# A change to a kernel

A Trainium2 kernel in raw Bass. Each change is traced through the code before it is run; then its result is given, and at the end why.

## The inputs

From the reference program:

~~~python
D_MODEL = 1024
BATCH = 1
SEQ = 512
DEPTH = 1
D_MIX = 2 * D_MODEL
D_CONV = D_MIX // 2
D_LRU = D_MIX - D_CONV
CONV_GROUPS = 8
LRU_HEADS = 8
LRU_HEAD_DIM = D_LRU // LRU_HEADS
CONV_KERNEL = 31
SHORT_CONV = 4
LRU_C = 8.0
D_IN = 3 * D_CONV + 2 * D_LRU
EPS = 1e-6
N_META = 16
GRID_W = 64
Q_BLOCK = 128
ROPE_THETA = 10000.0
MLA_HEADS = 4
Q_LORA = 256
KV_LORA = 128
NOPE_DIM = 128
ROPE_DIM = 64
V_DIM = 128
QK_DIM = NOPE_DIM + ROPE_DIM
GQA_HEADS = 4
GQA_KV_HEADS = 2
GQA_DIM = 128
AXIAL_HALF = GQA_DIM // 2
MLA_WIDTH = MLA_HEADS * V_DIM
GQA_WIDTH = GQA_HEADS * GQA_DIM
MIX_WIDTH = MLA_WIDTH + GQA_WIDTH
IN_SPLITS = (Q_LORA, KV_LORA, ROPE_DIM, GQA_HEADS * GQA_DIM, GQA_KV_HEADS * GQA_DIM, GQA_KV_HEADS * GQA_DIM)
IN_COLS = sum(IN_SPLITS)
IN_OFFSETS = tuple(int(o) for o in np.cumsum(IN_SPLITS)[:-1])
N_EXPERTS = 32
TOP_K = 4
D_FF = D_MODEL
SWIGLU_LIMIT = 7.0
SWIGLU_ALPHA = 1.702
RMS_EPS = 1e-6
LN_EPS = 1e-5
DEEPNORM_ALPHA = (2.0 * DEPTH) ** 0.25
def setup_inputs(seed=0):
    out = dict(first_inputs(seed))
    for name, value in second_inputs(seed + 1).items():
        if name != "x":
            out[name + "_2"] = value
    return out
def setup_inputs(seed=0):
    import zlib
    import numpy as np
    out = dict(_drawn_inputs(seed))
    spreads = {}
    factors = {'dw_b': 4.444,
     'cln_b': 6.888,
     'pw2_b': 3.803,
     'br': 8.0,
     'bi': 4.67,
     'g_q_a_2': 4.67,
     'g_q_gqa_2': 5.606,
     'g_k_gqa_2': 5.089,
     'b_router_2': 3.538,
     'b_gate_up_2': 8.0,
     'b_down_2': 6.41,
     'ln2_b_2': 2.853}
    for name, (base, spread) in spreads.items():
        noise = np.random.default_rng([zlib.crc32(name.encode()), seed]).standard_normal(out[name].shape)
        drawn = base * np.exp(spread * noise) if base else spread * noise
        out[name] = __import__('jax').numpy.asarray(drawn.astype(out[name].dtype))
    for name, factor in factors.items():
        out[name] = (out[name] * factor).astype(out[name].dtype)
    return out
~~~

## The kernel

This version passes the check below. Parts that the changes do not touch are left out, as marked.

~~~python
from contextlib import ExitStack
import math
import concourse.bass as bass
from concourse import mybir
F32 = mybir.dt.float32
F32R = mybir.dt.float32r
I32 = mybir.dt.int32
U32 = mybir.dt.uint32
ALU = mybir.AluOpType
ACT = mybir.ActivationFunctionType
AX = mybir.AxisListType
P = 128
D = 1024
KD = D // P
T = 512
TC = T // P
# ... lines 17 to 24 left out
E = 32
TOPK = 4
# ... lines 27 to 30 left out
NONE = 4096.0
ITEMS = 64
BLOCKS = E * 4
# ... lines 34 to 43 left out
for _name, _n in (("ident", P), ("ones", P), ("mean", P), ("before", P), ("iota", P), ("over_e", 96), ("over_t", 96),
                  ("dst", 16), ("part1", 1), ("tok", TC), ("eps6", 1), ("eps5", 1), ("hln2", 1), ("tiny", 1), ("one", 1)):
# ... lines 46 to 79 left out
class Steps:
    def __init__(self, eng, sem):
        self.eng, self.sem, self.n = eng, sem, 0
    def go(self, ins):
        self.n += 1
        ins.then_inc(self.sem, 1)
    def wait(self):
        self.eng.wait_ge(self.sem, self.n)
    def link(self, ins):
        self.go(ins)
        self.wait()
def program(nc, a, out, h1_dram, y_dram):
    slot_rows = nc.dram_tensor("slot_rows", (P * BLOCKS, 2), F32, kind="Internal").ap()
    slot_blocks = slot_rows.rearrange("(p b) w -> p b w", b=BLOCKS)
    with ExitStack() as ctx:
        sems = {}
        def sig(name):
            if name not in sems:
                sems[name] = ctx.enter_context(nc.semaphore(name))
            return sems[name]
        def sb(name, shape, dt=F32):
            return ctx.enter_context(nc.sbuf_tensor(name, shape, dt))
        ps = ctx.enter_context(nc.psum_tensor("ps", [P, 8, 512], F32))
# ... lines 103 to 117 left out
        with nc.sbuf_tensor("arena_head", [P, R_FROM], F32):
            with nc.sbuf_tensor("arena_r", [P, R_TO - R_FROM], F32R) as arena_r:
                pass
        FILL_AT = ARENA - 842
# ... lines 122 to 129 left out
        def cst(name, lo=0, hi=None, p=P):
            o, n = CONST[name]
            return const[0:p, o + lo:o + (n if hi is None else hi)]
# ... lines 133 to 161 left out
        fill = arena[:, FILL_AT:FILL_AT + 2 * BLOCKS].rearrange("p (b w) -> p b w", w=2)
        fill_i = arena[:, FILL_AT:FILL_AT + 2 * BLOCKS].bitcast(I32).rearrange("p (b w) -> p b w", w=2)
# ... lines 164 to 235 left out
        h1 = h
# ... lines 237 to 251 left out
        gT = m3.take(T, of=arena_r)
# ... lines 253 to 267 left out
        gates = m3.take(TC, TOPK)
        dcur = m3.take(TC, 2)
        cum3 = m3.take(E)
        oh1 = gsig[:, 0, :].rearrange("p (t n) -> p t n", t=TC)
# ... lines 272 to 297 left out
        spare, ln_shift = col("spare", 1), col("ln_shift", TC)
# ... lines 299 to 302 left out
        idx_first = sb("idx_first", [P, 2], I32)
        slot_first = sb("slot_first", [P, 2])
        idx_g, idx_s, gate_s = slots[:, 0:1].bitcast(I32), slots[:, 2:3].bitcast(I32), slots[:, 3:4]
        pair_rows = slots[:, 4:36].rearrange("p (j w) -> p j w", w=2)
        pair_rows_i = slots[:, 4:36].bitcast(I32).rearrange("p (j w) -> p j w", w=2)
        row_at = sb("row_at", [P, TC * TOPK], I32)
        bint = sb("bint", [1, ITEMS], I32)
        eint = sb("eint", [1, ITEMS], I32)
        nint = sb("nint", [1, 1], I32)
# ... lines 312 to 314 left out
        ONE = cst("one")
        IDENT = cst("ident")
# ... lines 317 to 360 left out
        def both_rows(tt, e):
            ident = cst("ident")
            return tt(eo[:], ident[:, bass.ds(e, 1)].to_broadcast([P, P]), ident[:, bass.ds(e + E, 1)].to_broadcast([P, P]),
# ... lines 364 to 422 left out
        def _(sp):
# ... lines 424 to 489 left out
            with sp.Fori(1, n_items) as i:
                e = sp.value_load(eint[0:1, bass.ds(i, 1)], min_val=0, max_val=E - 1)
                for j in range(EXPERT_TILES):
                    before = (i - 1) if j < SLOTS else i
                    wait_alone(sp, sig("lo_ready"), sp.to_reg(before * PAIRS + (LEAD + (j - SLOTS) % EXPERT_TILES + 1)))
# ... lines 495 to 497 left out
            for t in range(TC):
                sp.dma_start(ybuf[t], y_dram[t * P:(t + 1) * P, :]).then_inc(sig(f"side{t}_in"), 16)
# ... lines 500 to 507 left out
        def _(pool):
# ... lines 509 to 528 left out
            for k in range(KD):
                G.tensor_scalar(crep[:, k, :], cst("ones"), c_act[:, k:k + 1], None, ALU.mult).then_inc(sig("crep"), 1)
# ... lines 531 to 533 left out
            pool.wait_ge(sig("slots_made"), 2)
# ... lines 535 to 554 left out
            pool.dma_start(tab[:, 0:TC, :], a["tab"][0:T, :].rearrange("(t p) n -> p t n", p=P)).then_inc(sig("tab_in"), 16)
            pool.dma_start(tab[0:META, TC, :], a["tab"][T:L, :]).then_inc(sig("tab_in"), 16)
            load_rows(qk_rows[:], "g_qk", 2 * P + E, sig("rows2_in"))
            pool.wait_ge(sig("o_taken"), 8 * TC)
            pool.dma_start(wrouter, a["w_router_2"].rearrange("(k p) e -> p k e", p=P)).then_inc(sig("router_in"), 16)
            load_rows(ln_rows[:, 0, :], "ln1_g", D, sig("ln_rows_in"))
            load_rows(ln_rows[:, 1, :], "ln1_b", D, sig("ln_rows_in"))
            for q in range(2):
                pool.dma_start(bgu_raw[q * E:(q + 1) * E, :], a["b_gate_up_2"][:, :]).then_inc(sig("bgu_in"), 16)
            nc.gpsimd.memset(bgu_raw[2 * E:, :], 0.0).then_inc(sig("pads_zero"), 1)
            pool.wait_ge(sig("pads_zero"), 3)
            for q in range(3):
                pool.dma_start(bdown_raw[q * E:(q + 1) * E, :], a["b_down_2"][:, :]).then_inc(sig("bias_in"), 16)
            nc.gpsimd.memset(bdown_raw[3 * E:, :], 0.0).then_inc(sig("pads_zero"), 1)
            pool.wait_ge(sig("pads_zero"), 4)
            nc.gpsimd.memset(xe, 0.0).then_inc(sig("pads_zero"), 1)
            pool.wait_ge(sig("pads_zero"), 5)
            pool.wait_ge(sig("o_used"), 5)
            nc.gpsimd.memset(gm4[:, :, 3 * E:], 0.0).then_inc(sig("pads_zero"), 1)
            for t in range(TC):
                pool.wait_ge(sig("h1_ready"), t + 1)
# ... lines 576 to 588 stand in the diff
                                             bounds_check=last_token, oob_is_err=False).then_inc(sig("gathered"), 16)
            def store_pairs(lo, hi):
                for j in range(lo, hi):
                    nc.gpsimd.indirect_dma_start(out=slot_rows, out_offset=bass.IndirectOffsetOnAxis(row_at[:, j:j + 1], 0), in_=pair_rows[:, j, :],
                                                 in_offset=None, bounds_check=last_slot, oob_is_err=True).then_inc(sig("slots_stored"), 16)
            pool.wait_ge(sig("idx0_ready"), 1)
            gather(idx_first[:, 0:1])
            pool.wait_ge(sig("oh_ready"), 1)
            by_k = lambda x: x.rearrange("p (t k) e -> p t k e", t=TC)
            pst.link(G.tensor_tensor(by_k(mkt), by_k(mk), posm.rearrange("p t (o e) -> p t o e", o=1).to_broadcast([P, TC, TOPK, E]), ALU.mult))
            for n in (16, 8, 4, 2):
                pst.link(G.tensor_tensor(mkt[:, :, 0:n], mkt[:, :, 0:n], mkt[:, :, n:2 * n], ALU.add))
            pst.link(G.tensor_tensor(place, mkt[:, :, 0], mkt[:, :, 1], ALU.add))
            pst.link(G.tensor_scalar(over, place, float(P), None, ALU.is_ge))
            for x in (2 * P, 3 * P):
                pst.link(G.tensor_scalar(over_x, place, float(x), None, ALU.is_ge))
                pst.link(G.tensor_tensor(over, over, over_x, ALU.add))
            pst.link(G.tensor_scalar(place, place, float(BLOCKS), None, ALU.mult))
            pst.link(G.tensor_scalar(over, over, float(1 - P * BLOCKS), None, ALU.mult))
            pst.link(G.tensor_tensor(place, place, over, ALU.add))
            pst.link(G.tensor_scalar(over, if4, 4.0, None, ALU.mult))
            pst.link(G.tensor_tensor(place, place, over, ALU.add))
            pst.link(G.tensor_copy(row_at[:], place))
            pool.wait_ge(sig("slots_made"), 3)
            store_pairs(0, 2)
            pool.wait_ge(sig("idx0_ready"), 4)
            pool.wait_ge(sig("xt_ps"), 2)
            gather(idx_first[:, 1:2])
            store_pairs(2, 8)
            pool.wait_ge(sig("y_ready"), 1)
            pool.wait_ge(sig("idx0_ready"), 3)
            pool.dma_start(slot_s, slot_first[:]).then_inc(sig("slot_s_in"), 16)
            pool.wait_ge(sig("hi_used"), SPLITS + 11)
            both_rows(nc.gpsimd.tensor_tensor, 1)
            store_pairs(8, TC * TOPK)
            pool.wait_ge(sig("list_ready"), 3)
# ... lines 625 to 633 stand in the diff
                    b = pool.value_load(bint[0:1, bass.ds(item, 1)], min_val=0, max_val=BLOCKS - 1)
                    pool.dma_start(dst.rearrange("p (o w) -> p o w", o=1), slot_blocks[:, bass.ds(b, 1), :]).then_inc(signal, 16)
                wait_alone(pool, sig("xt_ps"), pool.to_reg(m * 2 + 2))
                wait_alone(pool, sig("slot_g_in"), pool.to_reg(m * 16))
                gather(idx_g)
                wait_alone(pool, sig("y_ready"), pool.to_reg(m + 1))
                scatter()
                wait_alone(pool, sig("gathered"), pool.to_reg(m * 16 + 32))
                load_slots(slot_g, m + 2, sig("slot_g_in"))
                wait_alone(pool, sig("scattered"), pool.to_reg(m * 16))
                load_slots(slot_s, m, sig("slot_s_in"))
                wait_alone(pool, sig("hi_used"), pool.to_reg(m * CHUNKS + (SPLITS + 11)))
                e = pool.value_load(eint[0:1, bass.ds(m + 1, 1)], min_val=0, max_val=E - 1)
                both_rows(nc.gpsimd.tensor_tensor, e)
            nc.gpsimd.memset(mark[:, 0:1], 0.0).then_inc(sig("rows_added"), 1)
            wait_alone(pool, sig("gathered"), n_items * 16 + 16)
            wait_alone(pool, sig("slot_g_in"), n_items * 16)
            pool.wait_ge(sig("ln_rows_in"), 64)
            for t in range(TC - 1):
                pool.wait_ge(sig("ln2_normed"), t + 1)
                nc.gpsimd.tensor_tensor(ybuf[t], ybuf[t], ln_rows[:, 1, :], ALU.add).then_inc(sig("out_ready"), 1)
        @block.tensor
        def _(pe):
# ... lines 657 to 666 left out
            def channel_mean(pe):
                pe.wait_ge(sig("gates_taken"), 16)
                for k in range(KD):
                    pe.wait_ge(sig("conv"), k + 1)
                    i = nc.tensor.matmul(ps[:, 4, :], cst("mean"), vc[:, k, :], start=(k == 0), stop=(k == KD - 1))
                i.then_inc(sig("mod_cols"), 1)
            def channel_var(pe):
                for k in range(KD):
                    pe.wait_ge(sig("v_act"), k + 1)
                    i = nc.tensor.matmul(ps[:, 5, :], cst("mean"), v_tmp[:, k, :], start=(k == 0), stop=(k == KD - 1))
# ... lines 677 to 738 left out
            def item_index(one, bank):
                for c in range(TC):
                    i = mm(ps[:, bank, 0:2], one[:, c, :], dcur[:, c, :], start=(c == 0), stop=(c == TC - 1))
                i.then_inc(sig("idx_ps"), 1)
# ... lines 743 to 745 left out
                return i
            def experts(pe):
                def running(lo, hi, lhs, cols, start, stop):
                    return mm(ps[:, 3 if lo < TC else 2, lo % TC * E:(lo % TC + hi - lo) * E], cst(lhs), cols, start=start, stop=stop)
                every = routed.rearrange("p t e -> p (t e)")
                pe.wait_ge(sig("masks"), TC)
                running(0, 3, "before", every[:, 0:3 * E], True, False)
                running(1, 3, "ones", every[:, 0:2 * E], False, False)
                running(2, 3, "ones", every[:, 0:E], False, True)
                running(3, 4, "ones", cum3, True, False)
                pe.wait_ge(sig("masks"), TC + 1)
                running(3, 4, "before", routed[:, 3, :], False, True).then_inc(sig("lists_ps"), 1)
                running(4, 5, "ones", cum3, True, False)
                running(4, 5, "ones", routed[:, 3, :], False, True).then_inc(sig("lists_ps"), 1)
                pe.wait_ge(sig("masks"), TC + 2)
                pe.wait_ge(sig("pads_zero"), 6)
                for c in range(TC):
                    i = nc.tensor.transpose(ps[:, 5, c * P:(c + 1) * P], gm4[:, c, :], IDENT)
                    if c < 2:
                        i.then_inc(sig(("hi_used", "lo_used")[c]), (SPLITS, SPLITS // 2)[c])
# ... lines 766 to 774 stand in the diff
                pe.wait_ge(sig("over_ready"), 2)
# ... lines 776 to 781 stand in the diff
                n_items = pe.value_load(nint[0:1, 0:1], min_val=E, max_val=E + 16)
                with pe.Fori(0, n_items) as i:
                    def product(c, banks, lhs, k, x_, w_, start, stop):
                        w = split[:, w_, c % SPLITS, :]
                        for q in range(2):
                            m = mm(ps[:, banks + q, :], lhs[:, x_, k, :], w[:, q * 512:(q + 1) * 512], start=start, stop=stop)
                        return m
                    def pair(p, banks, lhs, k, start, stop):
                        for n_ in range(2):
                            c = 2 * p + n_
                            pe.wait_ge(sig("hi_ready"), i * CHUNKS + (c + 1))
                            product(c, banks, lhs, k + n_, 0, 0, start and n_ == 0, False)
                            if p == 10 and n_ == 0:
                                pe.wait_ge(sig("at_lo"), i * 2 + 4)
                            product(c, banks, lhs, k + n_, 1, 0, False, False).then_inc(sig("hi_used"), 1)
                            if p == 9 and n_ == 0:
                                turns_within()
                        pe.wait_ge(sig("lo_ready"), i * PAIRS + (LEAD + p + 1))
                        product(2 * p, banks, lhs, k, 0, 1, False, False)
                        product(2 * p + 1, banks, lhs, k + 1, 0, 1, False, stop).then_inc(sig("lo_used"), 1)
                    def turns_within():
                        pe.wait_ge(sig("act_ready"), i * 2 + 2)
                        turn(actv[:, 512:1024], 6).then_inc(sig("at_ps"), 1)
                        pe.wait_ge(sig("gathered"), i * 16 + 32)
                        turn(xe[:, 0:512], 7).then_inc(sig("xt_ps"), 1)
                        turn(xe[:, 512:1024], 1).then_inc(sig("xt_ps"), 1)
                    pe.wait_ge(sig("xt_lo"), i * 2 + 2)
                    for half in range(2):
# ... lines 810 to 815 stand in the diff
                                    pe.wait_ge(sig("eo_ready"), i + 1)
                                for q in range(2):
                                    mm(ps[:, 2 * half + q, :], eo[:], bgu[:, half * D + q * 512:half * D + (q + 1) * 512], start=False, stop=False)
                            if half == 1 and p == 2:
                                pe.wait_ge(sig("act_ready"), i * 2 + 1)
                                turn(actv[:, 0:512], 6).then_inc(sig("at_ps"), 1)
                            pair(4 * half + p, 2 * half, xTs, 2 * p, p == 0, p == 3)
                    pe.wait_ge(sig("y_ready"), i + 1)
                    for p in range(4):
                        if p == 0:
                            pe.wait_ge(sig("at_lo"), i * 2 + 3)
                        if p == 2:
                            pe.wait_ge(sig("at_hi"), i * 2 + 2)
                        pair(8 + p, 4, aTs, 2 * p, p == 0, p == 3)
                def shares(t):
                    for q in range(2):
                        mm(ps[:, SUM_BANK[t] + q, :], gT[:, t * P:(t + 1) * P], bdown[:, q * 512:(q + 1) * 512], start=True, stop=False)
                def rows_so_far(t, lo, hi):
                    pe.wait_ge(sig(f"side{t}_in"), 16 * (2 * N_MOD // 4 + 1))
                    for q in range(lo, hi):
                        mm(ps[:, SUM_BANK[t] + q, :], IDENT, ybuf[t][:, q * 512:(q + 1) * 512], start=False, stop=False)
# ... lines 837 to 843 left out
                pe.wait_ge(sig("oh_ready"), 3)
# ... lines 845 to 973 left out
            def turn_h(i):
# ... lines 975 to 983 left out
                for k in range(KD):
                    dst = ps[:, b, k * META:(k + 1) * META] if t == TC else ps[:, b + k // 4, (k % 4) * P:(k % 4 + 1) * P]
                    m = nc.tensor.transpose(dst, h[0:r, t, k * P:(k + 1) * P], cst("ident", 0, r, r))
# ... lines 987 to 1008 left out
            def turn_a(o):
# ... lines 1010 to 1014 left out
                for j in range(4):
# ... lines 1016 to 1018 left out
                    i = nc.tensor.transpose(ps[:, 0, j * P:j * P + r], src, cst("ident", 0, r, r))
                i.then_inc(sig("turned_ps"), 1)
            def turn_heads(t, n_, src, bank, first):
# ... lines 1022 to 1027 left out
                for j in range(n_):
                    i = nc.tensor.transpose(ps[:, bank, j * P:j * P + r], src[0:r, j * P:(j + 1) * P], cst("ident", 0, r, r))
# ... lines 1030 to 1118 left out
            def turn_h1(t):
                pe.wait_ge(sig("h1_ready"), t + 1)
                for k in range(KD):
                    i = nc.tensor.transpose(ps[:, OUT_BANK[t] + k // 4, (k % 4) * P:(k % 4 + 1) * P], h1[:, t, k * P:(k + 1) * P], IDENT)
# ... lines 1123 to 1159 left out
        def _(act):
# ... lines 1161 to 1174 left out
            st.link(A(rep[:, 0, :], ps[:, 4, :], ACT.Ln, bias=cst("eps6")))
            A(rep[:, 1, :], rep[:, 0, :], ACT.Exp, scale=-0.5).then_inc(sig("rstd"), 1)
            def lru_act(j):
# ... lines 1178 to 1187 left out
                st.go(A(s, r, ACT.Tanh, scale=rate[:, j:j + 1]))
# ... lines 1189 to 1192 left out
                st.link(A(r, s, ACT.Ln, bias=cst("tiny")))
                A(s, s, ACT.Ln, bias=ONE).then_inc(sig("logs"), 1)
                act.wait_ge(sig("logd"), j + 1)
                A(r, r, ACT.Exp, scale=0.5, bias=cst("hln2")).then_inc(sig("mult"), 1)
# ... lines 1197 to 1261 left out
            st.link(A(rep[:, 0, :], ps[:, 5, :], ACT.Ln, bias=cst("eps6")))
# ... lines 1263 to 1305 left out
            def z_rstd(unit):
# ... lines 1307 to 1309 left out
                st.link(A(z_ln[:, c_], z_ss[:, c_], ACT.Ln, scale=1.0 / P, bias=cst("eps6")))
                A(z_ss[:, c_], z_ln[:, c_], ACT.Exp, scale=-0.5).then_inc(sig("z_rstd"), 1)
            def a_out(o):
# ... lines 1313 to 1316 left out
                if t < TC:
                    for k in range(2):
                        st.go(A(qanT[:, k, tk], ps[:, 0, k * P:(k + 1) * P], ACT.Copy, scale=ch("g_q_a", k)))
# ... lines 1320 to 1429 left out
            def o_scale(t):
# ... lines 1431 to 1434 left out
                st.link(A(o_ln[:, c_], o_ss[:, c_], ACT.Ln, scale=1.0 / 512, bias=cst("eps6")))
# ... lines 1436 to 1440 left out
            def h1_rstd(t):
                act.wait_ge(sig("ln_var"), t + 1)
                st.link(A(ln_ln[:, t:t + 1], bn_mv[:, t, 1:2], ACT.Ln, bias=cst("eps5")))
# ... lines 1444 to 1472 left out
            h1_rstd(1)
            h1_out(0)
            h1_rstd(2)
            h1_out(1)
            h1_out(2)
            h1_rstd(3)
            def gate_exp(t):
                act.wait_ge(sig("best"), t + 1)
                A(gates[:, t, :], v8[:, t, 0:TOPK], ACT.Exp, bias=nv0[:, t:t + 1], accum_out=gsum[:, t:t + 1]).then_inc(sig("gate_exp"), 1)
            for t in range(TC - 1):
                gate_exp(t)
            h1_out(3)
            gate_exp(TC - 1)
            act.wait_ge(sig("gate_exp"), TC)
            A(unused, ONE, ACT.Sigmoid)
            act.wait_ge(sig("turned_gates"), 1)
            A(gT, ps[:, 5, :], ACT.Copy).then_inc(sig("gT"), 1)
            def high(x, q, bank, signal):
                A(x[:, 0, 4 * q:4 * q + 4, :], ps[:, bank, :].rearrange("p (k n) -> p k n", k=4), ACT.Copy).then_inc(signal, 1)
            for q in range(2):
# ... lines 1493 to 1498 stand in the diff
                act.wait_ge(sig("slot_s_in"), n * 16 + 16)
                A(ysb, ps[:, 4:6, :].rearrange("p a b -> p (a b)"), ACT.Copy, scale=gate_s[:]).then_inc(sig("y_ready"), 1)
            with act.Fori(0, n_items) as i:
                def split_high(lo, hi):
                    for c in range(lo, hi):
                        if c % 2 == 0:
                            j = c // 2
                            act.wait_ge(tile_ready[j % SLOTS], i * 32 + 16 * (loads_before[j % SLOTS] + j // SLOTS + 1))
                        act.wait_ge(sig("hi_used"), i * CHUNKS + (c + 1))
                        if c % 2 == 0:
                            act.wait_ge(sig("lo_ready"), i * PAIRS + (c // 2 + 1))
                        A(split[:, 0, c % SPLITS, :], chunk(c), ACT.Copy).then_inc(sig("hi_ready"), 1)
                def sigmoid(half):
                    act.wait_ge(sig("lo_used"), i * PAIRS + (4 * (half + 1) + SPLITS // 2))
                    gu = ps[:, 2 * half:2 * half + 2, :].rearrange("p b (n o) -> p (b n) o", o=2)
                    A(glu[:, half, :], gu[:, :, 0], ACT.Relu, scale=-1.0, bias=top).then_inc(sig("glu_ready"), 1)
                    act.wait_ge(sig("glu_ready"), i * 2 + (half + 1))
                    A(gsig[:, half, :], glu[:, half, :], ACT.Sigmoid, scale=-SWALPHA, bias=sig_top).then_inc(sig("gsig_ready"), 1)
                split_high(0, 4)
                output(i)
# ... lines 1519 to 1547 left out
        def _(dve):
# ... lines 1549 to 1576 left out
            def scaled(lo, hi):
                for k in range(lo, hi):
                    st.go(V.tensor_tensor(hT[:, k, :], hT[:, k, :], rep[:, 1, :], ALU.mult))
            def channel_gain(g):
                c_ = slice(4 * g, 4 * g + 4)
                dve.wait_ge(sig("mod_cols"), g + 1)
                st.go(V.tensor_tensor(shift[:, c_], ps[:, 5 + g, 0:4], ch("mod_b", 4 * g, 4), ALU.add))
                st.link(V.tensor_tensor(gain[:, c_], ps[:, 5 + g, 4:8], ch("mod_b", 8 + 4 * g, 4), ALU.add))
                V.scalar_tensor_tensor(gain[:, c_], gain[:, c_], 1.0, ch("norm_g", 4 * g, 4), ALU.add, ALU.mult).then_inc(sig("vectors"), 1)
            def rest_of(lo, hi):
                for k in range(lo, hi):
                    dve.wait_ge(sig("hT_hi"), k + 1)
                    V.tensor_tensor(hT_low[k], hT[:, k, :], hT_hi[k], ALU.subtract).then_inc(sig("hT_low"), 1)
# ... lines 1590 to 1610 left out
            def one_tap(j, bank):
# ... lines 1612 to 1633 left out
                else:
                    st.go(i)
# ... lines 1636 to 1643 left out
            def weights_low(s):
                dve.wait_ge(sig("w_hi"), split_count(s))
                split_free(dve, s)
                c_ = slice(0, split_wide(s))
                hi, lo = split_parts(s)
                V.tensor_tensor(lo[:, c_], tile(ring_tile(s))[:, c_], hi[:, c_], ALU.subtract).then_inc(sig("w_lo"), 1)
            def lru_vec(j):
                r, ig, s, al = (lru[:, q, :] for q in range(4))
                dve.wait_ge(sig("logs"), j + 1)
                V.tensor_tensor(r, r, s, ALU.subtract).then_inc(sig("logd"), 1)
                st.link(V.tensor_tensor(ig, ig, xs[:, j % 2, :], ALU.mult))
                dve.wait_ge(sig("mult"), j + 1)
                dve.wait_ge(sig("a_ready"), j + 1)
                st.link(V.tensor_tensor(ig, ig, r, ALU.mult))
                V.tensor_tensor_scan(s, al, ig, 0.0, ALU.mult, ALU.add).then_inc(sig("scan"), 1)
                dve.wait_ge(sig("scan"), j + 1)
                if j == 4:
                    dve.wait_ge(sig("tap_added"), ADDED[KD])
                V.tensor_tensor(ylru[:, j, :], s, lsil[:, j % 2, :], ALU.mult).then_inc(sig("ylru"), 1)
            dve.wait_ge(sig("pads_zero"), 2)
            rest_of(1, 4)
# ... lines 1665 to 1672 stand in the diff
                if n < 16:
                    dve.wait_ge(sig("u_ready"), 2 * n + 2)
                    dve.wait_ge(sig("u_sig"), n + 1)
                if n < KD:
                    V.tensor_tensor(v[:, n, TAPS - 1:], ps[:, b, :], sgt[:, n % 2, :], ALU.mult).then_inc(sig("u_taken"), 1)
                    if n >= 5:
                        weights_low(n + 2 - N_IN)
                    conv_taps((13, 14, 14, 18, 18, 14, 14, 12)[n], n, n < KD - 1)
                elif n < 16:
                    j = n - 8
                    dve.wait_ge(sig("xs_begun"), j + 1)
                    if j >= 2:
                        dve.wait_ge(sig("ylru"), j - 1)
                    V.tensor_tensor(lsil[:, j % 2, :], ps[:, b + 1, :], sgt[:, n % 2, :], ALU.mult).then_inc(sig("u_taken"), 1)
                    x_ = xs[:, j % 2, :]
                    at = 0
                    for q in range(1, STAPS):
                        if q >= 2:
                            conv_taps(1)
                            dve.wait_ge(sig("dve_step"), at)
                        i = V.scalar_tensor_tensor(x_, lxb[:, j % 2, q:q + T], ch("sc_w", j * STAPS + q), x_, ALU.mult, ALU.add)
                        if q < STAPS - 1:
                            st.go(i)
# ... lines 1696 to 1702 left out
                else:
# ... lines 1704 to 1710 left out
                    if n == 19:
                        dve.wait_ge(sig("mod_cols"), 3)
                        for k in range(KD):
                            V.tensor_tensor(vc[:, k, :], vc[:, k, :], ps[:, 4, :], ALU.subtract).then_inc(sig("v_pass"), 1)
# ... lines 1715 to 1722 left out
                        for k in range(KD):
                            dve.wait_ge(sig("v_act"), 2 * KD + k + 1)
                            V.tensor_tensor(vc_lo[k], vc[:, k, :], vc_hi[k], ALU.subtract).then_inc(sig("v_pass"), 1)
# ... lines 1726 to 1728 left out
                    st.go(V.tensor_tensor(scs[:, c, :], ps[:, b, :], lsil[:, n % 2, :], ALU.mult))
# ... lines 1730 to 1732 left out
            for k in range(4, KD):
                dve.wait_ge(sig("parts_hi"), k - 3)
                V.tensor_tensor(ylru_lo[k], ylru[:, k, :], ylru_hi[k], ALU.subtract).then_inc(sig("parts"), 1)
# ... lines 1736 to 1740 left out
            for n in range(N_PW2):
# ... lines 1742 to 1744 left out
                for m in (2 * n, 2 * n + 1):
                    dve.wait_ge(sig("parts_hi"), 4 + m + 1)
                    V.tensor_tensor(scs_lo[m], scs[:, m, :], scs_hi[m], ALU.subtract).then_inc(sig("parts"), 1)
                weights_low(n + 2)
            for k in range(4):
                dve.wait_ge(sig("parts_hi"), 4 + KD + k + 1)
                V.tensor_tensor(ylru_lo[k], ylru[:, k, :], ylru_hi[k], ALU.subtract).then_inc(sig("parts"), 1)
# ... lines 1752 to 1764 left out
            for t in range(TC):
                dve.wait_ge(sig("x2"), t + 1)
                st.go(V.tensor_tensor(h_half[:, t, :], x2[:, t, 0:512], rows1[:, 0, 0:512], ALU.mult))
            st.wait()
            for t in range(TC):
                st.go(V.bn_stats(bn_part[:, t, 0:6], h_half[:, t, :]))
            for s in range(N_PW2 + 6, N_PW2 + N_OUT):
                weights_low(s)
            def norm_stats(t):
# ... lines 1774 to 1781 left out
                for q in range(1 if t < TC else 0, 2):
                    st.go(V.bn_stats(bn_part[0:r, t, 6 * q:6 * q + 6], h[0:r, t, q * 512:(q + 1) * 512]))
# ... lines 1784 to 1792 left out
            def norm_apply(i):
                t = ORDER[i]
                r = rows_of(t)
                for q in range(2):
                    c_ = slice(q * 512, (q + 1) * 512)
                    src = h_half[:, t, :] if q == 0 and t < TC else h[0:r, t, c_]
                    st.go(V.scalar_tensor_tensor(h[0:r, t, c_], src, bn_mv[0:r, t, 0:1], rows1[0:r, 1, c_], ALU.subtract, ALU.mult))
# ... lines 1800 to 1802 left out
            def h_low(i):
                t = ORDER[i]
                for q in range(2):
                    dve.wait_ge(sig("hT2"), max(2 * i + q + 1, 2))
                    V.tensor_tensor(hz[t][:, 1, 4 * q:4 * q + 4, :], turned_h(i, q), hz[t][:, 0, 4 * q:4 * q + 4, :], ALU.subtract).then_inc(sig("hT_lo"), 1)
# ... lines 1808 to 1845 left out
            def rotate(dst1, dst2, x1, x2_, cos, sin, t1, t2, signal=None):
                st.go(V.tensor_tensor(t1, x1, cos, ALU.mult))
                st.link(V.tensor_tensor(t2, x2_, sin, ALU.mult))
                st.link(V.tensor_tensor(dst1, t1, t2, ALU.subtract))
                st.go(V.tensor_tensor(t1, x1, sin, ALU.mult))
# ... lines 1851 to 1856 left out
            def rotate_a(o):
# ... lines 1858 to 1862 left out
                if t < TC:
                    st.go(V.tensor_scalar(zA[0:r, t, 0:256], zA[0:r, t, 0:256], ss[0:r, t, 0:1], None, ALU.mult))
                st.go(V.tensor_scalar(zA[0:r, t, 256:384], zA[0:r, t, 256:384], ss[0:r, t, 2:3], None, ALU.mult))
# ... lines 1866 to 1870 left out
            def rotate_heads(unit):
# ... lines 1872 to 1876 left out
                for q in range(n_):
                    st.go(V.scalar_tensor_tensor(z[0:r, t, q * P:(q + 1) * P], z[0:r, t, q * P:(q + 1) * P], ss[0:r, t, 3 + at + q:4 + at + q],
# ... lines 1879 to 1884 left out
                cc = tab[0:r, t, 64:128].rearrange("p (o a n) -> p o a n", o=1, a=2).to_broadcast([r, n_, 2, 32])
                sn = tab[0:r, t, 128:192].rearrange("p (o a n) -> p o a n", o=1, a=2).to_broadcast([r, n_, 2, 32])
# ... lines 1887 to 1898 left out
            def lo_of(low_, ps_, high_):
                V.tensor_tensor(low_, ps_, high_, ALU.subtract).then_inc(sig("qk_lo"), 1)
# ... lines 1901 to 1909 left out
            def kg_low(t):
                r = rows_of(t)
                dve.wait_ge(sig("turned"), AT_C + t + 1)
                for g in range(2):
                    i = V.tensor_tensor(kgT_lo[g][:, t * P:t * P + r], ps[:, 2 + t % 2, g * P:g * P + r], kgT[:, g, t * P:t * P + r], ALU.subtract)
# ... lines 1915 to 1921 left out
            def qp_low(t):
                dve.wait_ge(sig("qkn"), QP_DONE[t])
                for first, part in qpT[t]:
                    lower = part[ROPE:P]
                    i = V.tensor_tensor(lower, rope_ps(t, first, part)[ROPE:P], lower, ALU.subtract)
                i.then_inc(sig("qk_lo"), 1)
            def rotate_qp(t):
# ... lines 1929 to 1931 left out
                c1 = tab[:, t, 0:32].rearrange("p (o n) -> p o n", o=1).to_broadcast([P, HM, 32])
                s1 = tab[:, t, 32:64].rearrange("p (o n) -> p o n", o=1).to_broadcast([P, HM, 32])
                t1 = rope[:, 0:128].rearrange("p (h n) -> p h n", h=HM)
                t2 = rope2[:, 0:128].rearrange("p (h n) -> p h n", h=HM)
                both = lambda x: x.rearrange("p h (o n) -> p h o n", o=1).to_broadcast([P, HM, 2, 32])
                st.go(V.tensor_tensor(t1, qv[:, :, 0, :], c1, ALU.mult))
# ... lines 1938 to 1940 left out
                st.link(V.tensor_tensor(dv[:, :, :, 0, :], both(t1), both(t2), ALU.subtract))
                st.go(V.tensor_tensor(t1, qv[:, :, 0, :], s1, ALU.mult))
# ... lines 1943 to 2007 left out
            def mix_low(i):
# ... lines 2009 to 2014 left out
                V.scalar_tensor_tensor(lo[:, c_], tile(T_O + n)[:, c_], ch("g_o", 4 * (n // 2) + kk), hi[:, c_], ALU.mult, ALU.subtract).then_inc(sig("w_lo"), 1)
# ... lines 2016 to 2021 left out
            def oT_low(t):
                for q in range(2):
                    dve.wait_ge(sig("oT"), 2 * t + q + 1)
                    V.tensor_tensor(oT[t][:, 1, 4 * q:4 * q + 4, :], ps[:, TURN_BANK[t] + q, :].rearrange("p (k n) -> p k n", k=4),
                                    oT[t][:, 0, 4 * q:4 * q + 4, :], ALU.subtract).then_inc(sig("oT_lo"), 1)
# ... lines 2027 to 2046 left out
            V.tensor_tensor(bgu[E:2 * E, :], bgu_raw[E:2 * E, :], bgu[E:2 * E, :], ALU.subtract).then_inc(sig("bgu_lo"), 1)
            V.tensor_tensor(bdown[2 * E:3 * E, :], bdown_raw[2 * E:3 * E, :], bdown[2 * E:3 * E, :], ALU.subtract).then_inc(sig("bgu_lo"), 1)
            def h1_norm(t):
                dve.wait_ge(sig("o_used"), (2, 3, 4, 6)[t])
                for half in range(2):
                    c_ = slice(half * 512, (half + 1) * 512)
                    st.go(V.scalar_tensor_tensor(h1[:, t, c_], h[:, t, c_], ALPHA, ps[:, OUT_BANK[t] + half, :], ALU.mult, ALU.add))
                st.wait()
                for q in range(2):
                    st.go(V.bn_stats(bn_part[:, t, 6 * q:6 * q + 6], h1[:, t, q * 512:(q + 1) * 512]))
# ... lines 2057 to 2061 left out
                st.link(V.scalar_tensor_tensor(h1[:, t, :], h1[:, t, :], bn_mv[:, t, 0:1], ln_rows[:, 0, :], ALU.subtract, ALU.mult))
                dve.wait_ge(sig("ln_rstd"), t + 1)
                V.scalar_tensor_tensor(h1[:, t, :], h1[:, t, :], ln_rstd[:, t:t + 1], ln_rows[:, 1, :], ALU.mult, ALU.add).then_inc(sig("h1_ready"), 1)
            def spread(x, n):
                return x.rearrange("p (m o) -> p m o", o=1).to_broadcast([P, x.shape[1], n])
            def over_k(x, n):
                return x.rearrange("p (t k) e -> p t e k", t=n)
            def choose(t):
# ... lines 2070 to 2076 left out
                st.link(V.tensor_tensor(mk[:, k_, :], cst("iota", 0, E).rearrange("p (o e) -> p o e", o=1).to_broadcast([P, TOPK, E]),
                                        spread(if4[:, k_], E), ALU.is_equal))
                V.tensor_reduce(routed[:, t:t + 1, :], over_k(mk[:, k_, :], 1), AX.X, ALU.add).then_inc(sig("masks"), 1)
            def gates_of(lo, hi):
                n, k_ = hi - lo, slice(TOPK * lo, TOPK * hi)
                dve.wait_ge(sig("gate_exp"), hi)
                st.link(V.reciprocal(gsum[:, lo:hi], gsum[:, lo:hi]))
                st.link(V.scalar_tensor_tensor(gates[:, lo:hi, :], gates[:, lo:hi, :], 1.0 / ALPHA, spread(gsum[:, lo:hi], TOPK), ALU.mult, ALU.mult))
                st.link(V.tensor_tensor(mkt[:, k_, :], mk[:, k_, :], spread(gates[:, lo:hi, :].rearrange("p t k -> p (t k)"), E), ALU.mult))
                st.link(V.tensor_reduce(gmat[:, lo:hi, :], over_k(mkt[:, k_, :], n), AX.X, ALU.add))
                return V.tensor_copy(gm4[:, lo:hi, E:3 * E].rearrange("p t (o e) -> p t o e", o=2),
                                     gmat[:, lo:hi, :].rearrange("p t (o e) -> p t o e", o=1).to_broadcast([P, n, 2, E]))
            def one_hot(dst, expert):
                V.tensor_tensor(dst, cst("iota").rearrange("p (o e) -> p o e", o=1).to_broadcast([P, TC, P]),
                                posm[:, :, expert:expert + 1].to_broadcast([P, TC, P]), ALU.is_equal).then_inc(sig("oh_ready"), 1)
            def low(x, q, bank, signal):
                V.tensor_tensor(x[:, 1, 4 * q:4 * q + 4, :], ps[:, bank, :].rearrange("p (k n) -> p k n", k=4),
                                x[:, 0, 4 * q:4 * q + 4, :], ALU.subtract).then_inc(signal, 1)
            for t in range(TC - 1):
                h1_norm(t)
            dve.wait_ge(sig("o_used"), 5)
            choose(0)
            h1_norm(TC - 1)
            for t in range(1, TC - 1):
                choose(t)
            dve.wait_ge(sig("masks"), TC - 1)
            st.link(V.tensor_tensor(cum3, routed[:, 0, :], routed[:, 1, :], ALU.add))
# ... lines 2104 to 2110 stand in the diff
            st.link(V.tensor_scalar(over_b, cst("over_t"), 1.0 / P, NONE / P, ALU.mult, ALU.add))
            st.go(V.scalar_tensor_tensor(over_b, cst("over_e"), 4.0, over_b, ALU.mult, ALU.add))
            st.go(V.memset(sig_top, SWALPHA * LIMIT))
            st.go(V.tensor_copy(eint[0:1, 0:E], cst("iota", 0, E)[0:1, :]))
            st.go(V.tensor_scalar(bint[0:1, 0:E], cst("iota", 0, E)[0:1, :], 4.0, None, ALU.mult))
            V.memset(glu[:, 0, 0:1], 0.0).then_inc(sig("lin_ready"), 2)
            V.memset(glu[:, 1, 0:1], 0.0).then_inc(sig("at_lo"), 2)
            both_rows(V.tensor_tensor, 0)
            V.memset(mark[:, 1:2], 0.0).then_inc(sig("lo_ready"), LEAD)
            st.wait()
            choose(TC - 1)
            gates_of(TC - 1, TC).then_inc(sig("masks"), 1)
            dve.wait_ge(sig("masks"), TC + 2)
            st.go(V.tensor_copy(dcur[:, :, 1], gm4[:, :, 0]))
            dve.wait_ge(sig("lists_ps"), 1)
# ... lines 2126 to 2148 stand in the diff
            st.link(V.tensor_tensor(ftmp, feq, over_b, ALU.mult))
# ... lines 2150 to 2158 stand in the diff
            dve.wait_ge(sig("lin_ready"), 2)
            dve.wait_ge(sig("at_lo"), 2)
            dve.wait_ge(sig("list_ready"), 1)
            n_items = dve.value_load(nint[0:1, 0:1], min_val=E, max_val=E + 16)
            with dve.Fori(0, n_items) as i:
                def split_low(p):
                    s_ = slice(2 * p % SPLITS, 2 * p % SPLITS + 2)
                    dve.wait_ge(sig("hi_ready"), i * CHUNKS + (2 * p + 2))
                    dve.wait_ge(sig("lo_used"), i * PAIRS + (p + 1))
                    V.tensor_tensor(split[:, 1, s_, :].rearrange("p a b -> p (a b)"), chunk_pair(p),
                                    split[:, 0, s_, :].rearrange("p a b -> p (a b)"), ALU.subtract).then_inc(sig("lo_ready"), 1)
                def clip_linear(half):
                    dve.wait_ge(sig("glu_ready"), i * 2 + (half + 1))
                    gu = ps[:, 2 * half:2 * half + 2, :].rearrange("p b (n o) -> p (b n) o", o=2)
                    V.tensor_scalar(actv[:, half * 512:(half + 1) * 512], gu[:, :, 1], LIMIT, -LIMIT, ALU.min, ALU.max)
                def gate_part(half):
                    gu = ps[:, 2 * half:2 * half + 2, :].rearrange("p b (n o) -> p (b n) o", o=2)
                    dve.wait_ge(sig("gsig_ready"), i * 2 + (half + 1))
                    V.scalar_tensor_tensor(gsig[:, half, :], gu[:, :, 0], LIMIT, gsig[:, half, :], ALU.min, ALU.mult).then_inc(sig("lin_ready"), 1)
                def activation(half):
# ... lines 2179 to 2207 left out
            for t in range(TC):
                i = V.tensor_scalar(oh_last[:, t, :], cst("iota"), float(t * P), last_rows, ALU.add, ALU.is_equal)
            i.then_inc(sig("oh_ready"), 1)
            wait_alone(dve, sig("y_ready"), n_items + 1)
            V.scalar_tensor_tensor(y_last[1], ps[:, 4:6, :].rearrange("p a b -> p (a b)"), gate_s[:], y_last[0], ALU.mult, ALU.subtract).then_inc(sig("y_ready"), 1)
            def last_stats(t):
                dve.wait_ge(sig("sum_ps"), t + 1)
                for q in range(2):
                    st.go(V.bn_stats(bn_part[:, t, 6 * q:6 * q + 6], ps[:, SUM_BANK[t] + q, :]))
                st.wait()
                V.bn_aggr(bn_mv[:, t, :], bn_part[:, t, :]).then_inc(sig("ln_var"), 1)
            def last_gain(t):
                sums = ps[:, SUM_BANK[t]:SUM_BANK[t] + 2, :].rearrange("p a b -> p (a b)")
                dve.wait_ge(sig("ln_var"), TC + t + 1)
                V.scalar_tensor_tensor(ybuf[t], sums, bn_mv[:, t, 0:1], ln_rows[:, 0, :], ALU.subtract, ALU.mult).then_inc(sig("ln2_vec"), 1)
# ... lines 2223 to 2243 left out
def _constants():
# ... lines 2245 to 2251 left out
    put("ones", 1.0)
# ... lines 2253 to 2256 left out
    put("over_t", (np.tile([1, 2, 3], E) * P - NONE)[None, :])
    t, k = np.divmod(np.arange(16), TOPK)
    put("dst", k[None, :] * T + t[None, :] * P + p[:, None] - NONE)
    put("part1", p[:, None] + 1)
    put("tok", np.arange(TC)[None, :] * P + p[:, None])
# ... lines 2262 to 2267 left out
def kernel(**inputs):
# ... lines 2269 to 2300 left out
    y_dram = nc.dram_tensor("y_rows", (TOPK * T, D), F32, kind="Internal").ap()
    out = nc.dram_tensor("out_0", (T, D), F32, kind="ExternalOutput").ap()
    program(nc, a, out, h1_dram, y_dram)
    r = run_bass_kernel_spmd(nc, [feeds], core_ids=[0])
    return r.results[0]["out_0"].reshape(1, T, D)
~~~

## The check

Each version is built for the chip and then run in the instruction-level simulator with its race detector on. The run must end, and the outputs must be finite and agree with the reference within bounds. A version can fail by a data race, a semaphore race, a deadlock, NaN or inf, wrong values, a read of memory that it has not written, or a refusal by the build. The simulator fills memory that was never written with NaN and refuses most reads of bytes that still belong to an earlier tile.

## Change 1, to the kernel above

~~~diff
--- before.py
+++ after.py
@@ -576,13 +576,11 @@
                 pool.dma_start(h1_dram[t * P:(t + 1) * P, :], h1[:, t, :]).then_inc(sig("h1_stored"), 16)
             for t in range(TC):
                 pool.dma_start(y_dram[t * P:(t + 1) * P, :], h1[:, t, :]).then_inc(sig("y_begun"), 16)
-            pool.dma_start(y_dram[T:T + P, :], h1[:, 0, :]).then_inc(sig("y_begun"), 16)
             load_rows(ln_rows[:, 0, :], "ln2_g", D, sig("ln_rows_in"))
             load_rows(ln_rows[:, 1, :], "ln2_b", D, sig("ln_rows_in"))
             pool.wait_ge(sig("pads_zero"), 6)
             pool.wait_ge(sig("h1_stored"), 16 * TC)
             last_token = pool.to_reg(T - 1)
-            last_row = pool.to_reg(T + P - 1)
             last_slot = pool.to_reg(P * BLOCKS - 1)
             def gather(rows):
                 nc.gpsimd.indirect_dma_start(out=xe, out_offset=None, in_=h1_dram, in_offset=bass.IndirectOffsetOnAxis(rows, 0),
@@ -625,9 +623,9 @@
             n_items = pool.value_load(nint[0:1, 0:1], min_val=E, max_val=E + 16)
             def scatter():
                 nc.gpsimd.indirect_dma_start(out=y_dram, out_offset=bass.IndirectOffsetOnAxis(idx_s, 0), in_=ysb, in_offset=None,
-                                             bounds_check=last_row, oob_is_err=True, compute_op=ALU.add).then_inc(sig("scattered"), 16)
+                                             bounds_check=last_token, oob_is_err=False, compute_op=ALU.add).then_inc(sig("scattered"), 16)
             pool.wait_ge(sig("slots_stored"), 16 * (TC * TOPK + 1))
-            pool.wait_ge(sig("y_begun"), 16 * (TC + 1))
+            pool.wait_ge(sig("y_begun"), 16 * TC)
             pool.dma_start(slot_g.rearrange("p (o w) -> p o w", o=1), slot_blocks[:, 8:9, :]).then_inc(sig("slot_g_in"), 16)
             with pool.Fori(1, n_items) as m:
                 def load_slots(dst, item, signal):
@@ -766,9 +764,7 @@
                 i.then_inc(sig("turned_gates"), 1)
                 pe.wait_ge(sig("oh_ready"), 1)
                 item_index(oh, 7)
-                pe.wait_ge(sig("oh_ready"), 2)
-                item_index(oh1, 1)
-                pe.wait_ge(sig("idx0_ready"), 4)
+                pe.wait_ge(sig("idx0_ready"), 3)
                 pe.wait_ge(sig("gathered"), 16)
                 turn(xe[:, 0:512], 7).then_inc(sig("xt_ps"), 1)
                 turn(xe[:, 512:1024], 1).then_inc(sig("xt_ps"), 1)
@@ -776,6 +772,8 @@
                 for q in range(2):
                     i = mm(ps[:, 3, q * E:(q + 1) * E], evb[0:E, q, :], cst("ident", 0, E, E), start=True, stop=True)
                 i.then_inc(sig("lists_ps"), 1)
+                pe.wait_ge(sig("oh_ready"), 2)
+                item_index(oh1, 6)
                 pe.wait_ge(sig("gT"), 2)
                 pe.wait_ge(sig("bgu_lo"), 2)
                 pe.wait_ge(sig("list_ready"), 1)
@@ -810,6 +808,7 @@
                         pe.wait_ge(sig("lin_ready"), i * 2 + (half + 1))
                         if half == 1:
                             pe.wait_ge(sig("list_ready"), 3)
+                            pe.wait_ge(sig("idx0_ready"), 4)
                         for p in range(4):
                             if p == 1:
                                 if half == 0:
@@ -1493,6 +1492,7 @@
                 act.wait_ge(sig("xt_ps"), q + 1)
                 high(xTs, q, 7 - 6 * q, sig("xt_hi"))
             act.wait_ge(sig("list_ready"), 1)
+            act.wait_ge(sig("gT"), 2)
             n_items = act.value_load(nint[0:1, 0:1], min_val=E, max_val=E + 16)
             def output(n):
                 act.wait_ge(sig("lo_used"), n * PAIRS + SPLITS // 2)
@@ -1665,8 +1665,7 @@
             weights_low(-N_INR)
             rest_of(4, KD)
             weights_low(-N_INR + 1)
-            V.tensor_scalar(fill_i[:, :, 0], cst("tok", TC - 1, TC).to_broadcast([P, BLOCKS]), float(P), None,
-                            ALU.add).then_inc(sig("slots_made"), 1)
+            V.tensor_scalar(fill_i[:, :, 0], cst("ones", 0, BLOCKS), NONE, None, ALU.mult).then_inc(sig("slots_made"), 1)
             V.memset(fill[:, :, 1], 0.0).then_inc(sig("slots_made"), 1)
             for n in range(N_IN):
                 b = 2 * (n % 2)
@@ -2104,7 +2103,6 @@
             V.tensor_tensor(cum3, cum3, routed[:, 2, :], ALU.add).then_inc(sig("masks"), 1)
             st.go(gates_of(0, TC - 1))
             st.go(V.tensor_scalar(dcur[:, :, 0], cst("tok"), -NONE, None, ALU.add))
-            st.go(V.tensor_scalar(spare, cst("tok", TC - 1, TC), float(P), None, ALU.add))
             st.go(V.tensor_copy(pair_rows_i[:, :, 0].rearrange("p (t k) -> p t k", t=TC), spread(cst("tok"), TOPK)))
             st.go(V.memset(top, LIMIT))
             st.go(V.memset(eps5y, EPS_LN2 / ALPHA ** 2))
@@ -2126,23 +2124,18 @@
             st.link(V.scalar_tensor_tensor(posm.rearrange("p t e -> p (t e)"), ps[:, 3, 0:TC * E], 1.0, routed.rearrange("p t e -> p (t e)"), ALU.add, ALU.mult))
             st.link(V.tensor_scalar(posm, posm, -1.0, None, ALU.add))
             one_hot(oh, 0)
-            one_hot(oh1, 1)
             dve.wait_ge(sig("lists_ps"), 2)
             for t in range(3):
                 st.go(V.tensor_scalar(flags[:, :, t], ps[:, 2, 0:E], float(P * (t + 1)), None, ALU.is_gt))
             dve.wait_ge(sig("idx_ps"), 1)
             V.tensor_scalar(idx_first[:, 0:1], ps[:, 7, 0:1], NONE, None, ALU.add).then_inc(sig("idx0_ready"), 1)
-            V.tensor_scalar(slot_first[:, 0:1].bitcast(I32), ps[:, 7, 0:1], NONE, spare, ALU.add, ALU.min).then_inc(sig("idx0_ready"), 1)
+            V.tensor_scalar(slot_first[:, 0:1].bitcast(I32), ps[:, 7, 0:1], NONE, None, ALU.add).then_inc(sig("idx0_ready"), 1)
             V.tensor_copy(slot_first[:, 1:2], ps[:, 7, 1:2]).then_inc(sig("idx0_ready"), 1)
+            V.tensor_copy(pair_rows[:, :, 1], gates.rearrange("p t k -> p (t k)")).then_inc(sig("slots_made"), 1)
             st.wait()
             fl = flags.rearrange("p e t -> p (e t)")
             st.link(V.tensor_tensor_scan(fsum, cst("ones", 0, 96), fl, 0.0, ALU.mult, ALU.add))
             V.tensor_scalar(nint[0:1, :], fsum[0:1, 95:96], float(E), None, ALU.add).then_inc(sig("list_ready"), 1)
-            V.tensor_copy(pair_rows[:, :, 1], gates.rearrange("p t k -> p (t k)")).then_inc(sig("slots_made"), 1)
-            dve.wait_ge(sig("gT"), 1)
-            V.tensor_tensor(gT[E:2 * E, :], ps[E:2 * E, 5, :], gT[E:2 * E, :], ALU.subtract).then_inc(sig("gT"), 1)
-            dve.wait_ge(sig("idx_ps"), 2)
-            V.tensor_scalar(idx_first[:, 1:2], ps[:, 1, 0:1], NONE, None, ALU.add).then_inc(sig("idx0_ready"), 1)
             st.link(V.scalar_tensor_tensor(feq, fsum, cst("part1"), fl, ALU.is_equal, ALU.mult))
             st.link(V.tensor_tensor(ftmp, feq, cst("over_e"), ALU.mult))
             st.link(V.tensor_reduce(ev, ftmp, AX.X, ALU.add))
@@ -2150,9 +2143,14 @@
             st.link(V.tensor_reduce(bv, ftmp, AX.X, ALU.add))
             for q, x in enumerate((ev, bv)):
                 V.tensor_scalar(evb[:, q, :], cst("ones"), x, None, ALU.mult).then_inc(sig("over_ready"), 1)
+            one_hot(oh1, 1)
+            dve.wait_ge(sig("gT"), 1)
+            V.tensor_tensor(gT[E:2 * E, :], ps[E:2 * E, 5, :], gT[E:2 * E, :], ALU.subtract).then_inc(sig("gT"), 1)
             for q in range(2):
                 dve.wait_ge(sig("xt_hi"), q + 1)
                 low(xTs, q, 7 - 6 * q, sig("xt_lo"))
+            dve.wait_ge(sig("idx_ps"), 2)
+            V.tensor_scalar(idx_first[:, 1:2], ps[:, 6, 0:1], NONE, None, ALU.add).then_inc(sig("idx0_ready"), 1)
             dve.wait_ge(sig("lists_ps"), 3)
             V.tensor_copy(eint[0:1, E:], ps[0:1, 3, 0:E]).then_inc(sig("list_ready"), 1)
             V.tensor_copy(bint[0:1, E:], ps[0:1, 3, E:2 * E]).then_inc(sig("list_ready"), 1)
~~~

### Trace

1. The hunks, in order.
   - Pool drops the fifth `y_begun` copy (rows 512 to 639) and `last_row`.
   - `scatter` bounds at `last_token`, skipping instead of raising, and the `y_begun` wait becomes 16*TC = 64.
   - PE moves `item_index(oh1, ...)` from bank 1 before the xe turns to bank 6 after the `evb` products. The bank 7 turn waits `idx0_ready` 3 instead of 4.
   - PE adds `idx0_ready` 4 at half 1. ACT adds `gT` 2 before its loop.
   - DVE fills the table index with 4096 and drops the `spare` write.
   - DVE moves `one_hot(oh1, 1)`, the low part of gT, the `idx_first[:, 1:2]` write and the third `slots_made`.

2. Values of an empty slot. `fill_i[:, :, 0]` is [128,128] and `cst("ones", 0, BLOCKS)` is [128,128], so the product 4096 is converted to int32 exactly. For items 0 and 1, `dcur[:, :, 0]` is tok - 4096. An empty column of the one-hot product is 0, and adding NONE gives 4096; a filled one gives tok. All pads therefore read 4096, above 511.

3. Does a pad reach memory? `gather` already has `oob_is_err=False` with `last_token` = 511, and earlier pads in the slot table were 512+p, so it skipped those rows too. `scatter` now skips 4096. The h1 values that `y_begun` puts in rows 0 to 511 stay. The final loads take `y_dram[t * P:(t + 1) * P, :]`, rows 0 to 511 only, so the uninitialised rows from 512 on are never read, and the accumulate does not touch them. No repeated destination is written, which matters because the Trainium skill warns that repeated indices in one accumulate scatter lose additions.

4. Count for `y_begun`: four copies times 16 is 64, exactly the new wait. `slots_stored` is untouched at 16 * 17.

5. The last item. `oh_last` compares `iota + t*P`, at most 511, with `last_rows`. A pad of 4096 matches nothing, as 512+p did. Its computation is in left-out lines, as is any other use of `spare`. No printed line reads `spare` after the change.

6. `idx0_ready` increments, all on DVE: 1 for `idx_first[:, 0:1]`, 2 and 3 for `slot_first`, 4 for `idx_first[:, 1:2]`. The first three read bank 7. Could the PE turn into bank 7 meet them? It waits for 3, so all three reads are complete. The turn into bank 1 formerly needed 4 because the second index sat there; that index is now in bank 6.

7. Bank 6. PE writes `ps[:, 6, 0:2]`, DVE reads after `idx_ps` 2, and the next printed PE write is `turn(actv[:, 0:512], 6)` at half 1, p 2. Half 1 first waits `idx0_ready` 4, so the read is finished. Earlier occupants of bank 6 would be output or turned-h1 data; PE cannot reach `masks` without the router results derived from them. The exact `OUT_BANK` is left out. ACT's reads around that time are of banks 7 and 1 and, in `output(0)`, banks 4 and 5, none of bank 6.

8. Banks 3 and 2. The `evb` products overwrite bank 3 after `over_ready` 2, later than DVE's posm read. Half 1 waits `list_ready` 3 for the bank 3 reads. DVE's bank 2 reads for `flags` precede `list_ready` 1 through `st.wait()`.

9. Bank 5. DVE's gT subtraction now comes later than before. Could ACT's `output(0)` read banks 4 and 5 at the same time? The Trainium skill's PSUM page says that two engines on one bank and quadrant collide, reads included. ACT waits `gT` 2 before its loop, so that subtraction is complete. PE also waits `gT` 2 before its loop, hence before writing bank 5.

10. Cycle check.
   - DVE after `over_ready` needs `gT` 1, which ACT gives after `turned_gates`.
   - `xt_hi` 2 needs `xt_ps` 2, which needs `idx0_ready` 3 and `gathered` 16. Pool's first gather needs only `idx0_ready` 1.
   - `idx_ps` 2 needs PE past `over_ready` 2 and `oh_ready` 2, both produced earlier on DVE.
   - `lists_ps` 3 is before that on PE.
   - Pool's wait for `idx0_ready` 4 needs only these.
   - ACT's `gT` 2 comes after its `high` copies, so DVE's need for `xt_hi` cannot be blocked by it. No cycle remains.

11. `idx_first[:, 1:2]` is read by Pool after 4. The second gather overwrites xe after `xt_ps` 2, so both turns have read it.

12. The third `slots_made`. The gates are complete after `gates_of(TC - 1, TC)` and the wait on `masks` TC + 2. The index column of `pair_rows` was issued before an earlier `st.wait()`. Pool's stores at 3 therefore see both columns. Increments 1 and 2 were long before on DVE.

13. Lifetimes of oh1, posm and dcur. `oh1` is `gsig[:, 0, :]`. ACT's first sigmoid write there needs `lo_used` from PE's loop, which follows `item_index(oh1, 6)` in PE order, and the skill's tensor page states that matmuls complete in order. posm has no printed writer after it is made, and Pool only reads it.

14. Could `evb`, `feq` or `ftmp` share bytes with oh1, or `xTs` with dcur? The old order had `idx_ps` 2 between those uses; now DVE writes oh1 while PE may still read `evb`, and ACT writes `xTs` while PE may still need dcur. oh1 could share with `evb` only if it lies in the gsig area. `dcur` is taken from `m3` beside `gates` and `cum3`. The remaining placements are left out, and no printed line shows an overlap.

15. Weighing. Values, counts, banks and waits all hold in printed lines. The riskiest new access is the bank 6 index read against the in-loop turn, closed by `pe.wait_ge(sig("idx0_ready"), 4)`. The residual risk is hidden buffer sharing for the later oh1, which would appear as a data race. The forecast is a pass.

Verdict before the run: it passes the check (chance of passing: 77 in 100).

### Result

The version passed the check. It also gave the right result on a Trainium2 chip.

## Why change 1 passed

A near version failed with a data race:

~~~text
PsumBankConflict: PSUM bank conflict (core 0): Activation READ(ps) and the earlier DVE READ(ps) both use PSUM bank 5, partitions 32-63, and nothing orders them: the earlier instruction is DVE instruction #976 and engine Activation is only synchronized with DVE instructions through #967.
Prior Instruction I-7950 : DVE TensorTensor wait:S[gT]>=1 out=[dt.float32r@arena_r_set+836688:[[25504, 32], [1, 512]]] in=[dt.float32@ps_set+133632:[[4096, 32], [1, 512]], dt.float32r@arena_r_set+836688:[[25504, 32], [1, 512]]] op=AluOpType.subtract  update:S[gT]++1
[cut]
~~~

From that version to this one:

~~~diff
--- before.py
+++ after.py
@@ -1493,4 +1493,5 @@
                 high(xTs, q, 7 - 6 * q, sig("xt_hi"))
             act.wait_ge(sig("list_ready"), 1)
+            act.wait_ge(sig("gT"), 2)
             n_items = act.value_load(nint[0:1, 0:1], min_val=E, max_val=E + 16)
             def output(n):
~~~

The easiest place to break is PSUM bank 5. DVE reads `ps[E:2 * E, 5, :]` (partitions 32-63) for the low part of `gT`, while ACT's `output(0)` reads `ps[:, 4:6, :]`.

Before the change, PE waited `idx0_ready` 4 before the xe turns. DVE gives that fourth increment after the `gT` subtraction, so ACT's wait on `xt_ps` came after it too. The change lowers PE's wait to 3 and puts the subtraction later, so that chain is gone.

`act.wait_ge(sig("gT"), 2)` restores the order. The near version lacks only this line. Its message names DVE #976, a TensorTensor subtract with `S[gT]>=1`, against an Activation read, with ACT ordered only through #967. The subtraction is the ninth DVE instruction after the one that gives `list_ready` 1 in the new order: `feq`, two `ftmp`, `ev`, `bv`, two `evb`, `oh1`, `gT`. So #967 is likely the `list_ready` increment.

The `slot_s_in` wait did not help. Pool waits `y_ready` 1 before its printed `slot_s` load, so an increment in left-out lines probably satisfies `output(0)`.

The deciding rule is in the message and the Trainium skill's PSUM page: two engines must not read one bank and quadrant unordered. The run on the chip was also right.

The trace in hindsight. The forecast was right. Step 9 decided it: it paired the later `gT` subtraction with `output(0)` in bank 5 and closed the pair with `gT` 2, as the near version's message confirms. It did not name the old protection, PE's `idx0_ready` 4 ahead of `xt_ps`. Steps 5, 7 and 14 rested partly on left-out lines: the last item's code, `OUT_BANK`, and the placement of `evb`, `dcur` and `xTs`. The passing simulator run settles those doubts for the checker, and the chip's result was right as well.

To carry over. When a semaphore wait is lowered or an instruction is moved later on its engine, list which other engines were ordered behind that instruction only through the old wait, and check each shared PSUM bank and quadrant, read against read included.
